# A change to a kernel

A Trainium2 kernel in raw Bass. Each change is traced through the code before it is run; then its result is given, and at the end why.

## The inputs

From the reference program:

~~~python
D_MODEL = 1024
BATCH = 1
SEQ = 512
DEPTH = 2
P_DIM = 256
D_FF = 2816
ML_HEADS = 4
ML_QK_DIM = 64
ML_V_DIM = 128
ML_CHUNK = 64
SW_Q_HEADS = 8
SW_KV_HEADS = 2
SW_HEAD_DIM = 64
WINDOW = 128
REL_BUCKETS = 32
REL_MAX_DIST = 128
EPS = 1e-6
ML_QK_W = ML_HEADS * ML_QK_DIM
ML_V_W = ML_HEADS * ML_V_DIM
SW_Q_W = SW_Q_HEADS * SW_HEAD_DIM
SW_KV_W = SW_KV_HEADS * SW_HEAD_DIM
SPLITS = (ML_QK_W, ML_QK_W, ML_V_W, ML_V_W, ML_HEADS, ML_HEADS, SW_Q_W, SW_KV_W, SW_KV_W, D_MODEL, D_MODEL)
D_IN = 2 * ML_QK_W + 2 * ML_V_W + 2 * ML_HEADS + SW_Q_W + 2 * SW_KV_W + 2 * D_MODEL
CHUNK = 128
D_MIX = D_MODEL
GMLP_HEADS = 4
GMLP_HEAD_DIM = 64
GMLP_W = GMLP_HEADS * GMLP_HEAD_DIM
SSD_HEADS = 6
SSD_HEAD_DIM = 64
SSD_W = SSD_HEADS * SSD_HEAD_DIM
SSD_GROUPS = 2
SSD_STATE = 64
SSD_CONV = 4
SSD_XBC = SSD_W + 2 * SSD_GROUPS * SSD_STATE
MLA_HEADS = 6
MLA_NOPE = 64
MLA_ROPE = 32
MLA_V = 64
MLA_W = MLA_HEADS * MLA_V
MLA_Q_RANK = 384
MLA_KV_RANK = 256
ROPE_BASE = 10000.0
def setup_inputs(seed=0):
    out = dict(first_inputs(seed))
    for name, value in second_inputs(seed + 1).items():
        if name != "x":
            out[name + "_2"] = value
    return out
def setup_inputs(seed=0):
    import zlib
    import numpy as np
    out = dict(_drawn_inputs(seed))
    spreads = {}
    factors = {'b_igate': 64.0,
     'q_norm': 6.9,
     'k_norm': 5.016,
     'sinks': 8.0,
     'ple_norm': 3.348,
     'norm_mix_g_2': 3.145,
     'gmlp_v_norm_g_2': 8.0,
     'gmlp_b_s_2': 8.0,
     'ssd_conv_b_2': 3.773,
     'ssd_norm_g_2': 18.49,
     'mla_q_norm_g_2': 8.0,
     'mla_kv_norm_g_2': 8.0,
     'norm_mlp_g_2': 2.956,
     'final_norm_g_2': 7.833,
     'ssd_d_2': 8.0}
    for name, (base, spread) in spreads.items():
        noise = np.random.default_rng([zlib.crc32(name.encode()), seed]).standard_normal(out[name].shape)
        drawn = base * np.exp(spread * noise) if base else spread * noise
        out[name] = __import__('jax').numpy.asarray(drawn.astype(out[name].dtype))
    for name, factor in factors.items():
        out[name] = (out[name] * factor).astype(out[name].dtype)
    return out
~~~

## The kernel

This version passes the check below. Parts that the changes do not touch are left out, as marked.

~~~python
from contextlib import ExitStack
import concourse.bass as bass
# ... lines 3 to 8 stand in the diff
P = 128
S = 512
D = 1024
KT = D // P
NT = S // P
# ... lines 14 to 16 left out
FT = D_FF // P
# ... lines 18 to 28 left out
HALF2 = FT2 // 2
SSD_H = 6
MLA_H = 6
MLA_D = 96
DT_COL = 1536
CQ_COL = 1542
KR_COL = 2182
MLA_SCALE = 1.0 / float(MLA_D) ** 0.5
RAW_SLOTS = 2
SPLIT_SLOTS = 4
TILE_BANKS = 4
AHEAD = SPLIT_SLOTS - 1
SLAB = 1024
B1_SLABS, B1_TILES = 192, 180
B2_SLABS, B2_TILES = 96, 88
# ... lines 44 to 50 stand in the diff
Q_MIX, Q_MLP, Q_CQ, Q_CKV, Q_SSD, Q_GV, Q_CB, Q_CW, R2 = 0, 8, 16, 19, 21, 24, 26, 31, 51
C_IDENT, C_ROT, C_DUP0, C_DUP1, C_MQS, C_MSQ, C_TRI, C_BACK = [P * n for n in range(8)]
C_SEL = C_ROT + MLA_D
CONSTS = 8 * P
TOEP = 384
TOEP_REP = P // SW_H
class Block1:
    base_slab, slabs, base_tile, tiles = 0, B1_SLABS, 0, B1_TILES
    norms, base_norm = 4, 0
class Block2:
    base_slab, slabs = 2 * B1_SLABS, B2_SLABS
    base_tile, tiles = 2 * B1_TILES, B2_TILES
# ... lines 63 to 65 left out
def at(layer, per_layer, const, i=None, step=0):
    e = const if layer is None else layer * per_layer + const
    return e if i is None else e + i * step
def program(nc, a):
    ctx = ExitStack()
# ... lines 71 to 77 stand in the diff
                offset = cursor[0]
                cursor[0] += (size + 31) // 32 * 32
            return nc.alloc_sbuf_tensor_at(name, shape, dt, offset=offset)
        def sem(name):
            return ctx.enter_context(nc.semaphore(name))
# ... lines 83 to 85 left out
        small = place("small", [P, 64])
# ... lines 87 to 97 left out
        xh = place("xh", [P, KT, S], F32R)
        xl = place("xl", [P, KT, S], F32R)
        raw = [place(f"raw{n}", [P, SLAB]) for n in range(RAW_SLOTS)]
        wh = [place(f"wh{n}", [P, SLAB], F32R) for n in range(SPLIT_SLOTS)]
        wl = [place(f"wl{n}", [P, SLAB], F32R) for n in range(SPLIT_SLOTS)]
        tmp_all = place("tmp_all", [P, 4, S])
        tmp = [tmp_all[:, n, :] for n in range(4)]
        rstd = place("rstd", [P, S])
        acc = place("acc", [P, S])
        var = place("var", [P, S])
        const = place("const", [P, CONSTS])
        ones = place("ones", [P, P])
        union = cursor[0]
        gate_h = place("gate_h", [P, KT, 8], F32R)
# ... lines 112 to 117 stand in the diff
        assert cursor[0] <= 63 * 2048 and union + 1280 <= cursor[0]
# ... lines 119 to 125 stand in the diff
            return place(name, shape, dt, offset=region + int(kb * 1024))
        hh = at_kb("hh", 0, [P, FT, S], F32R)
# ... lines 128 to 162 left out
        proj2 = at_kb("proj2", 0, [P, 18, S])
        q96 = at_kb("q96", 0, [MLA_D, MLA_H, S])
        k96 = at_kb("k96", 12, [MLA_D, MLA_H, S])
        conv = at_kb("conv", 36, [P, 5, S])
        xs_tok = at_kb("xs_tok", 46, [P, NT, 384])
        v_tok = at_kb("v_tok", 46, [P, NT, 384])
        cqh = at_kb("cqh", 52, [P, 3, S], F32R)
        cql = at_kb("cql", 58, [P, 3, S], F32R)
        ckh = at_kb("ckh", 64, [P, 2, S], F32R)
        ckl = at_kb("ckl", 68, [P, 2, S], F32R)
# ... lines 173 to 177 left out
        sd_w = at_kb("sd_w", 77, [P, 1280])
        sd_p = at_kb("sd_p", 82, [P, 1280])
# ... lines 180 to 187 stand in the diff
        out_tok = at_kb("out_tok", 32, [P, NT, D])
        assert region + 88 * 1024 <= nc.sbuf_usable_end, (region + 88 * 1024, nc.sbuf_usable_end)
        ident = const[:, C_IDENT:C_IDENT + P]
# ... lines 191 to 197 stand in the diff
        B4, B5, B6, B7 = (mb[:, n, :] for n in range(4))
        scratch = nc.dram_tensor("toeplitz_rows", [SW_H, P, TOEP], F32, kind="Internal").ap()
        names = """split_done slab_used hi_ready tile_ready tile_evacuated setup_first setup_const setup_rows setup_rel
# ... lines 201 to 207 left out
            sig_done mixed_ready p_landed p_turned pt_split sg_done kr_landed
            gelu_done gv_squared gv_ss gv_inv gv_rs gv_normed gv_turned gv_copied ws_landed ws_turned ws_copied
# ... lines 210 to 220 stand in the diff
            return at(L, B.tiles, B.base_tile + t + 1 + TILE_BANKS, i, step)
        def tiles_in(B, L, t, i=None, step=0):
            return at(L, B.tiles, B.base_tile + t + 1, i, step)
# ... lines 224 to 229 left out
        def _(sp):
            def load(B, L, n, view, src, i=None, step=0):
                need = sp.lower_val(at(L, B.slabs, B.base_slab + n + 1, i, step))
                sp.dma_start(view(raw[n % RAW_SLOTS]), src).wait_op(s.split_done, need, "sem-ge")\
                  .then_inc(raw_landed[n % RAW_SLOTS], 16)
            def as3(kt, c):
                return lambda r: r[:, 0:kt * c].rearrange("p (k c) -> p k c", k=kt)
            def cols(w, L, c0, width, i=None, step=0):
                c = c0 if i is None else i * step + c0
                sl = slice(c0, c0 + width) if i is None else bass.ds(c, width)
                return w[bass.ds(L, 1), :, sl].rearrange("l (k p) c -> p (l k) c", p=P)
# ... lines 241 to 259 left out
            with sp.Fori(0, 2) as L:
# ... lines 261 to 267 left out
                    sp.dma_start(gate_raw[:], cols(a["w_in"], L, GATE_COL, 8)).wait_op(s.gate_split, need, "sem-ge")\
# ... lines 269 to 288 left out
                for j in range(KT):
                    if j == 5:
                        need = sp.lower_val(tiles_out(Block1, L, T_FFN2 + 51))
                        sp.dma_start(p_tok[:], a["p"][bass.ds(L, 1), 0].rearrange("l (t p) c -> p (l t) c", p=P))\
                          .wait_op(s.tile_evacuated, need, "sem-ge").then_inc(s.p_landed, 16)
                    load(Block1, L, S_PLE + j, as3(KT, P), cols(a["w_ple_gate"], L, j * P, P))
                for d in range(2):
                    load(Block1, L, S_PLE + 8 + d, as3(2, S), cols(a["w_ple"], L, d * S, S))
            sp.wait_ge(s.lg_read, 16)
            sp.dma_start(rope[:], a["rope_pack"]).then_inc(s.rope_landed, 16)
# ... lines 299 to 305 stand in the diff
                        sp.dma_start(ws_raw[:], a["gmlp_w_s_2"][bass.ds(L, 1)].rearrange("l h t s -> t (l h) s"))\
                          .wait_op(s.tile_evacuated, need, "sem-ge").then_inc(s.ws_landed, 16)
                        sp.dma_start(bs_now[:], a["gmlp_b_s_2"][bass.ds(L, 1)].rearrange("l h t -> (l h) t"))\
                          .then_inc(s.small_landed, 16)
                        with nc.allow_non_contiguous_dma("parameters of a few bytes"):
                            for c, name in ((0, "ssd_dt_bias_2"), (1, "ssd_a_log_2")):
                                sp.dma_start(dt_now[:, c:c + 1], a[name][bass.ds(L, 1), :].rearrange("l h -> h l"))\
                                  .then_inc(s.small_landed, 16)
                            for half in range(2):
                                skip = a["ssd_d_2"][bass.ds(L, 1), :].rearrange("l (i two) -> l two i", two=2)[:, half, :]
                                sp.dma_start(d_skip_now[half * 64:half * 64 + 64], skip.to_broadcast([64, 3]))\
# ... lines 317 to 332 stand in the diff
                for half in range(2):
                    n0 = S2_MLP + half * 2 * HALF2
                    with sp.Fori(0, HALF2 // 4) as i:
# ... lines 336 to 343 left out
            for t in range(NT):
                sp.wait_ge(s.fin_copied, 2 * t + 2)
                sp.dma_start(a["out"][0, t * P:(t + 1) * P, :], out_tok[:, t, :]).then_inc(s.stored, 16)
            sp.wait_ge(s.stored, 16 * NT)
        @block.gpsimd
        def _(gp):
            gp.memset(ones[:], 1.0).then_inc(s.consts_ready, 1)
# ... lines 351 to 366 left out
        def _(pe):
            def take_slab(B, L, n, i=None, step=0):
                pe.wait_ge(s.split_done, at(L, B.slabs, B.base_slab + n + 1 + RAW_SLOTS, i, step))
                return wh[n % SPLIT_SLOTS], wl[n % SPLIT_SLOTS]
            def open_tile(B, L, t, i=None, step=0):
                pe.wait_ge(s.tile_evacuated, at(L, B.tiles, B.base_tile + t + 1, i, step))
                return bank[(B.base_tile + t) % TILE_BANKS]
# ... lines 374 to 379 left out
            def unit(B, L, n, t, rh, rl, i=None, step=0, tstep=None, wait_k=None, width=P, kts=KT, c0=0, pitch=P,
                     new=True, inc=1, part_ready=s.xl_ready):
                tstep = step if tstep is None else tstep
                if new:
                    take_slab(B, L, n, i, step)
                out = open_tile(B, L, t, i, tstep)
                h, l = wh[n % SPLIT_SLOTS], wl[n % SPLIT_SLOTS]
                for k in range(kts):
                    if wait_k is not None:
                        pe.wait_ge(part_ready, wait_k(k))
                    c = k * pitch + c0
                    first = pe.matmul(out[0:width, :], h[:, c:c + width], rh[:, k, :], start=k == 0, stop=False)
                    if new and k == 0:
                        first.then_inc(s.slab_used, 1)
                    pe.matmul(out[0:width, :], h[:, c:c + width], rl[:, k, :], start=False, stop=False)
                    if k < kts - 1:
                        pe.matmul(out[0:width, :], l[:, c:c + width], rh[:, k, :], start=False, stop=False)
                last = pe.matmul(out[0:width, :], l[:, c:c + width], rh[:, kts - 1, :], start=False, stop=True)
                last.then_inc(s.tile_ready, inc)
                return last
# ... lines 400 to 449 left out
            def ffn(L, k, n, t, wh_count):
# ... lines 451 to 454 left out
                for half in range(2):
                    n0, t0 = n + 2 * FT + half * (FT // 2), t + 2 * FT + 4 * half
                    def down(q, i=None):
# ... lines 458 to 461 left out
                        for kk_ in range(2):
                            kt = 2 * q + kk_ if i is None else i * 8 + (2 * q + kk_)
                            first, end = i is None and q == 0 and kk_ == 0, q == FT // 2 - 1 and kk_ == 1
                            for d in range(4):
# ... lines 466 to 469 left out
                                last = three(out, h[:, c:c + P], l[:, c:c + P], hh[:, kt, :], hl[:, kt, :], first, end,
                                             new=kk_ == 0 and d == 0)
# ... lines 472 to 527 left out
                    def values(j):
                        if j == 0 and h:
                            pe.wait_ge(s.num_sq, at(L, ML_H, h))
                        if j == 0 and not h:
                            pe.wait_ge(s.v_copied, at(L, 5, 4))
                        pe.wait_ge(s.p_ready, at(L, 16, 4 * h + j + 1))
                        o = ML_OFF[j]
                        pj = ml_p[:, o:o + S - j * P]
                        pe.matmul(B6[:, j * P:S], mv_tok[:, j, h * P:(h + 1) * P], pj, start=j == 0, stop=j == 3)
                        pe.matmul(B7[32 * h:32 * h + 32, j * P:S], ones[:, 0:32], pj, start=j == 0, stop=j == 3)\
                          .then_inc(s.pv_done, 1)
# ... lines 539 to 571 left out
            def swa(L):
# ... lines 573 to 587 left out
                for u in range(5):
# ... lines 589 to 592 left out
                    src = var[32 * u:32 * u + 32, :] if u < 4 else tmp[3][0:32, :]
# ... lines 594 to 658 left out
            def ple(L):
# ... lines 660 to 671 left out
                for j in range(KT):
                    end = j == KT - 1
                    unit(Block1, L, S_PLE + 8 + j // 4, T_PLE + KT + j, pth, ptl, kts=2, c0=(j % 4) * P, pitch=S,
                         new=j % 4 == 0, inc=3 if end else 1)
            with pe.Fori(0, 2) as L:
                ffn(L, 0, S_FFN1, T_FFN1, 0)
                first_units(Block1, L, S_IN, T_IN, 1)
                with pe.Fori(1, 3) as i:
                    for u in range(4):
                        unit(Block1, L, S_IN + u, T_IN + u, xh, xl, i, 4)
                mlstm(L)
                swa(L)
                gated(L)
# ... lines 685 to 695 stand in the diff
                pe.wait_ge(s.gv_squared, at(L, 1, 1))
                pe.wait_ge(s.inv_var, norm_no(Block2, L, 0))
                for k in range(2):
                    last = pe.matmul(B4, ones[:], gv_sq[:, k, :], start=k == 0, stop=k == 1)
# ... lines 700 to 726 left out
            def ssd(L):
# ... lines 728 to 760 left out
                for h in range(SSD_H):
# ... lines 762 to 780 left out
                    if h == SSD_H - 1:
                        pe.wait_ge(s.c_rs, at(L, 1, 1))
                        pe.wait_ge(s.abc_copied, at(L, SSD_H, SSD_H))
# ... lines 784 to 786 left out
                        last.then_inc(s.c_bc, 1)
# ... lines 788 to 795 left out
                    last.then_inc(s.y_psum, 1)
            def mla(L):
# ... lines 798 to 839 stand in the diff
                    if c >= TILE_BANKS:
                        pe.wait_ge(s.ae_ready, at(L, 24, c - TILE_BANKS + 1))
# ... lines 842 to 848 stand in the diff
                    if c >= 2:
                        pe.wait_ge(s.at_copied, at(L, 24, c - 1))
                    for j in range(n + 1):
                        last = turn(mb[:, c % 2, j * P:(j + 1) * P], prob[:, c % 4, j * P:(j + 1) * P])
                    last.then_inc(s.at_ready, 1)
                def head_out(h):
                    half = 64 * (h % 2)
                    pe.wait_ge(s.at_copied, at(L, 24, 4 * h + 4))
                    if h >= 2:
                        pe.wait_ge(s.ao_done, at(L, MLA_H, h - 1))
# ... lines 859 to 861 left out
                    last.then_inc(s.ao_ready, 1)
# ... lines 863 to 871 left out
            with pe.Fori(0, 2) as L:
# ... lines 873 to 880 left out
                for half in range(2):
                    n0, t0 = S2_MLP + half * 2 * HALF2, T2_MLP + half * (HALF2 + 8)
# ... lines 883 to 887 left out
                    for dh in range(2):
                        n1, t1 = n0 + HALF2 + 8 * dh, t0 + HALF2 + 4 * dh
                        def down(q, i=None):
# ... lines 891 to 895 left out
                            for kk_ in range(2):
                                kt = 2 * q + kk_ if i is None else i * 8 + (2 * q + kk_)
                                first, end = i is None and q == 0 and kk_ == 0, q == 7 and kk_ == 1
                                for d in range(4):
                                    if first:
                                        open_tile(B, L, t1 + d)
                                    out = bank[(B.base_tile + t1 + d) % TILE_BANKS][:]
                                    c = kk_ * S + d * P
# ... lines 904 to 910 stand in the diff
            pe.wait_ge(s.fin_y, 1)
            for c in range(2 * NT):
# ... lines 913 to 919 left out
        def _(act):
            def round_hi(B, L, n, i=None, step=0):
                act.wait_ge(raw_landed[n % RAW_SLOTS],
# ... lines 923 to 929 stand in the diff
                    if n + k + AHEAD < B.slabs:
                        round_hi(B, L, n + k + AHEAD, i, step)
            def square_half(B, L, k, half):
# ... lines 933 to 935 left out
                act.activation(tmp_all[:], x_sb[:, 4 * half:4 * half + 4, :], ACT.Square).then_inc(s.sq_ready, 1)
            def norm(B, L, k, n):
# ... lines 938 to 943 left out
                act.activation(rstd[:], var[:], ACT.Sqrt).then_inc(s.rstd_ready, 1)
# ... lines 945 to 1108 left out
            def ssd(L):
# ... lines 1110 to 1134 left out
                act.wait_ge(s.tile_evacuated, tiles_out(Block2, L, T2_IN + U_Z + 2))
                act.activation(proj2[:, 4:7, :], proj2[:, 4:7, :], ACT.Silu).then_inc(s.z_silu, 1)
                for h in range(SSD_H):
                    if h < SSD_H - 1:
                        weights(h + 1)
                    if h == 3:
                        act.wait_ge(s.tile_evacuated, tiles_out(Block2, L, T2_IN + U_C + 4))
                        act.activation(c_sq[:], proj2[:, 13:18, :], ACT.Square).then_inc(s.c_squared, 1)
                    ahead(Block2, L, S2_IN + U_C + 1 + h, 1)
                    if h == 4:
# ... lines 1145 to 1157 stand in the diff
                act.activation(tmp[0][:], tmp[0][:], ACT.Sqrt).then_inc(s.y_rs, 1)
# ... lines 1159 to 1170 stand in the diff
                    if n == 0 and h >= 2:
                        act.wait_ge(s.ao_ready, at(L, MLA_H, h - 1))
                    act.activation(prob_t[h % 2][:, 0:n + 1, n * P:(n + 1) * P],
                                   mb[:, c % 2, 0:(n + 1) * P].rearrange("p (j q) -> p j q", j=n + 1), ACT.Copy)\
                       .then_inc(s.at_copied, 1)
                for c in range(NT * MLA_H):
                    n = c % NT
                    act.wait_ge(s.am_ready, at(L, 24, c + 1))
                    if c >= 4:
                        act.wait_ge(s.at_ready, at(L, 24, c - 3))
                    w = (n + 1) * P
                    act.activation(prob[:, c % 4, 0:w], bank[c % TILE_BANKS][:, 0:w], ACT.Exp,
                                   bias=small[:, 32 + n:33 + n], scale=MLA_SCALE,
                                   accum_out=small[:, 36 + n:37 + n]).then_inc(s.ae_ready, 1)
# ... lines 1185 to 1205 left out
        def _(dve):
# ... lines 1207 to 1214 left out
            def read_tile(B, L, t, out, scale, i=None, step=0, rows=(0, P), inc=1):
                dve.wait_ge(s.tile_ready, tiles_in(B, L, t, i, step))
                r0, r1 = rows
                return dve.tensor_tensor(out, bank[(B.base_tile + t) % TILE_BANKS][r0:r1, :], scale[r0:r1, :], ALU.mult)\
                          .then_inc(s.tile_evacuated, inc)
# ... lines 1220 to 1250 left out
            def scaled_tile(B, L, k, t, out, i=None, step=0, rows=(0, P), inc=1):
                dve.wait_ge(s.rstd_ready, norm_no(B, L, k))
                return read_tile(B, L, t, out, rstd, i, step, rows, inc)
            def add_x(B, L, t, j, scale=1.0, inc=1):
                dve.wait_ge(s.tile_ready, tiles_in(B, L, t))
                dve.scalar_tensor_tensor(out=x_sb[:, j, :], in0=bank[(B.base_tile + t) % TILE_BANKS][:], scalar=scale,
                                         in1=x_sb[:, j, :], op0=ALU.mult, op1=ALU.add).then_inc(s.tile_evacuated, inc)
# ... lines 1258 to 1365 left out
            def swa(L):
# ... lines 1367 to 1415 left out
                for b in range(8):
# ... lines 1417 to 1439 left out
                    src = B6[:, 0:2 * P].rearrange("p (i q) -> p i q", i=2)
# ... lines 1441 to 1475 left out
            with dve.Fori(0, 2) as L:
# ... lines 1477 to 1480 left out
                dve.wait_ge(s.small_landed, at(L, 3 * 16, 3 * 16))
# ... lines 1482 to 1489 left out
                ffn(L, 2, par1[:, R_FFN2:R_FFN2 + KT], par1[:, R_PLE:R_PLE + KT], T_FFN2, FT)
# ... lines 1491 to 1498 stand in the diff
                dve.drain()
                dve.tensor_scalar(conv[:, k, :], proj2[:, 7 + k, :], w(3), par2[:, Q_CB + k:Q_CB + k + 1], ALU.mult,
                                  ALU.add)
# ... lines 1502 to 1507 left out
            def gmlp(L):
# ... lines 1509 to 1513 left out
                invert(tmp[0][:], B4, 1.0 / (2 * P)).then_inc(s.gv_inv, 1)
# ... lines 1515 to 1539 left out
            def ssd(L):
# ... lines 1541 to 1581 left out
                for h in range(SSD_H):
# ... lines 1583 to 1599 left out
                    elif h == 4:
                        dve.wait_ge(s.c_ss, at(L, 1, 1))
# ... lines 1602 to 1604 left out
                        dve.reciprocal(tmp[2][:], tmp[2][:]).then_inc(s.c_inv, 1)
# ... lines 1606 to 1608 left out
                    if h % 2:
                        dve.wait_ge(s.y_psum, at(L, SSD_H, h + 1))
                        if h == 1:
                            dve.wait_ge(s.z_silu, at(L, 1, 1))
                        dve.scalar_tensor_tensor(out=conv[:, tile, :], in0=conv[:, tile, :], scalar=d_skip_now[:, tile:tile + 1],
                                                 in1=mb[:, 2 + tile % 2, :], op0=ALU.mult, op1=ALU.add)
                        dve.drain()
                        dve.tensor_tensor(conv[:, tile, :], proj2[:, 4 + tile, :], conv[:, tile, :], ALU.mult)\
# ... lines 1617 to 1637 stand in the diff
                                                    scalar=par2[:, Q_SSD + k:Q_SSD + k + 1], op1=ALU.mult)
# ... lines 1639 to 1658 stand in the diff
                    dve.tensor_reduce(small[:, 40 + n:41 + n], bank[c % TILE_BANKS][:, 0:(n + 1) * P], AX.X, ALU.max)
                    dve.drain()
                    dve.tensor_scalar(small[:, 32 + n:33 + n], small[:, 40 + n:41 + n], -MLA_SCALE, None, ALU.mult)\
                       .then_inc(s.am_ready, 1)
                def normed(c):
                    n = c % NT
                    dve.wait_ge(s.ae_ready, at(L, 24, c + 1))
# ... lines 1666 to 1668 left out
                    dve.tensor_scalar(prob[:, c % 4, 0:w], prob[:, c % 4, 0:w], small[:, 44 + n:45 + n], None, ALU.mult)\
                       .then_inc(s.ap_ready, 1)
                def head_split(h):
                    half = 64 * (h % 2)
                    dve.wait_ge(s.ao_ready, at(L, MLA_H, h + 1))
                    split(xh[half:half + 64, 5 + h // 2, :], xl[half:half + 64, 5 + h // 2, :],
                          mb[half:half + 64, 2 + h % 2, :]).then_inc(s.ao_done, 1)
# ... lines 1676 to 1678 left out
                for c in range(blocks):
                    if c + 2 < blocks:
                        biggest(c + 2)
                    normed(c)
# ... lines 1683 to 1696 stand in the diff
                dve.drain()
                norm(B, L, 0, g_first)
# ... lines 1699 to 1705 left out
                for half in range(2):
                    t0 = T2_MLP + half * (HALF2 + 8)
                    with dve.Fori(0, HALF2 // 4) as i:
                        for f in range(4):
# ... lines 1710 to 1713 left out
                            dve.drain()
# ... lines 1715 to 1721 stand in the diff
            norm(Last, None, 0, None)
# ... lines 1723 to 1727 left out
            for c in range(2 * NT):
                t, side = c // 2, c % 2
                dve.wait_ge(s.fin_turned, c + 1)
                dve.tensor_copy(out_tok[:, t, side * S:(side + 1) * S], mb[:, c % 4, :]).then_inc(s.fin_copied, 1)
# ... lines 1732 to 1734 left out
def constants(np):
# ... lines 1736 to 1738 left out
    for half in range(2):
# ... lines 1740 to 1750 left out
    dist = 255 - np.arange(TOEP)
    far = 16 + (np.log(np.maximum(dist, 1) / 16) / np.log(128 / 16) * 16).astype(np.int32)
    bucket = np.where(dist < 16, dist, np.minimum(far, 31))
# ... lines 1754 to 1766 stand in the diff
        'w_ple', 'norm_mix_g_2', 'w_in_2', 'gmlp_v_norm_g_2', 'gmlp_w_s_2', 'gmlp_b_s_2', 'ssd_conv_w_2', 'ssd_conv_b_2',
        'ssd_dt_bias_2', 'ssd_a_log_2', 'ssd_d_2', 'ssd_norm_g_2', 'mla_q_norm_g_2', 'mla_w_qb_2', 'mla_kv_norm_g_2',
        'mla_w_kvb_2', 'w_out_2', 'norm_mlp_g_2', 'mlp_w1_2', 'mlp_w2_2', 'final_norm_g_2']
# ... lines 1770 to 1784 left out
~~~

## The check

Each version is built for the chip and then run in the instruction-level simulator with its race detector on. The run must end, and the outputs must be finite and agree with the reference within bounds. A version can fail by a data race, a semaphore race, a deadlock, NaN or inf, wrong values, a read of memory that it has not written, or a refusal by the build. The simulator fills memory that was never written with NaN and refuses most reads of bytes that still belong to an earlier tile. The race detector takes semaphore waits and drains, with what follows from them, as order. Queue order serves between TensorE's matmuls and transposes, except in the row-tile case below; on another engine it does not order a compute instruction's write after an earlier compute instruction's read, whatever the distance. It also counts as data races, when nothing orders them, two engines on one PSUM bank and 32-partition quadrant, reads included; two matmuls from different row tiles of one tiling mode into one bank and quadrant; and two Pool instructions in which different Q7 cores both read or both write the same 16 partitions, the cores being counted from each operand's start partition. A wait on an engine's compute instruction covers its earlier compute instructions. Most reads of SBUF or PSUM bytes last written under another tensor's name are refused, padding included.

## Change 1, to the kernel above

~~~diff
--- before.py
+++ after.py
@@ -3,6 +3,7 @@
 from concourse import mybir
 F32 = mybir.dt.float32
 F32R = mybir.dt.float32r
+BF16 = mybir.dt.bfloat16
 ALU = mybir.AluOpType
 ACT = mybir.ActivationFunctionType
 AX = mybir.AxisListType
@@ -44,7 +45,7 @@
 S_FFN1, S_IN, S_GATE, S_A, S_B, S_OUT, S_FFN2, S_PLE = 0, 66, 84, 100, 104, 108, 116, 182
 T_FFN1, T_IN, T_GATE, T_A, T_B, T_OUT, T_FFN2, T_PLE = 0, 52, 70, 86, 94, 102, 110, 162
 S2_IN, S2_QB, S2_KVB, S2_OUT, S2_MLP = 0, 18, 21, 24, 32
-T2_IN, T2_QB, T2_KVB, T2_OUT, T2_MLP = 0, 18, 24, 30, 38
+T2_IN, T2_QB, T2_KVB, T2_OUT, T2_MLP = 0, 18, 24, 31, 39
 ORDER2 = [0, 1, 2, 3, 7, 8, 9, 10, 11, 12, 4, 5, 6, 13, 14, 15, 16, 17]
 U_DT, U_Z, U_C = 9, 10, 13
 R_FFN1, R_MIX, R_FFN2, R_PLE, R_MLOUT, R_QN, R_KN, R1 = 0, 8, 16, 24, 32, 36, 37, 38
@@ -71,7 +72,7 @@
     with ctx:
         cursor = [16512]
         def place(name, shape, dt=F32, offset=None):
-            size = 4
+            size = 2 if dt == BF16 else 4
             for n in shape[1:]:
                 size *= n
             if offset is None:
@@ -112,6 +113,7 @@
         gate_l = place("gate_l", [P, KT, 8], F32R)
         gate_raw = place("gate_raw", [P, KT, 8])
         sel4 = place("sel4", [ML_H, P])
+        mask16 = place("mask16", [P, 2, P], BF16, offset=union)
         a_col = place("a_col", [P, NT, SSD_H], offset=union + 1024)
         dt_col = place("dt_col", [P, NT, SSD_H], offset=union + 1024 + 96)
         c_col = place("c_col", [P, NT, ML_H])
@@ -119,7 +121,7 @@
         cursor[0] = 63 * 2048
         bias_at = cursor[0]
         bias = place("bias", [P, SW_H, 2 * P])
-        rope = place("rope", [MLA_D, 2, S], offset=bias_at)
+        rope = place("rope", [P, S], offset=bias_at)
         region = cursor[0]
         assert region % 2048 == 0
         def at_kb(name, kb, shape, dt=F32):
@@ -180,8 +182,7 @@
         y_sq = at_kb("y_sq", 77, [P, 3, S])
         c_sq = at_kb("c_sq", 14, [P, 5, S])
         k_rot = at_kb("k_rot", 26, [P, S])
-        rot_sin = at_kb("rot_sin", 28, [P, S])
-        v_ft = at_kb("v_ft", 30, [P, 2, S])
+        swapped = [at_kb(f"swapped{n}", 28 + 2 * n, [P, S]) for n in range(2)]
         prob = at_kb("prob", 60, [P, 4, S])
         prob_t = [at_kb(f"prob_t{n}", kb, [P, NT, S]) for n, kb in ((0, 72), (1, 52))]
         y_sb = at_kb("y_sb", 16, [P, KT, S])
@@ -191,7 +192,6 @@
         dup = [const[:, c:c + P] for c in (C_DUP0, C_DUP1)]
         mask_qs = const[:, C_MQS:C_MQS + P]
         mask_sq = const[:, C_MSQ:C_MSQ + P]
-        rot96 = const[0:MLA_D, C_ROT:C_ROT + MLA_D]
         tri_st = const[:, C_TRI:C_TRI + P]
         bank = [ctx.enter_context(nc.psum_tensor(f"bank{n}", [P, S], F32)) for n in range(4)]
         mb = ctx.enter_context(nc.psum_tensor("mb", [P, 4, S], F32))
@@ -210,11 +210,12 @@
             gm_psum gm_done conv_done conv_silu z_silu xs_turned xs_copied
             dt_pre dt_log dt_rows_done dcol_turned dcol_copied cb_ready cb_copied abc_ready abc_copied sw_ready
             sp_ready y_psum y_done y_squared y_ss y_inv y_rs y_bc y_bc_read y_scaled y_rounded ssd_done
-            c_squared c_ss c_inv c_rs c_bc c_scaled c_split rope_landed small_landed rot_psum rot_read rot_done
-            kv_done key_rows vt_psum vt_copied al_ready am_ready ae_ready ap_ready at_ready at_copied ao_ready ao_done
+            c_squared c_ss c_inv c_rs c_bc c_scaled c_split rope_landed small_landed acc_made rk_psum rot_done
+            key_rows al_ready am_ready ae_ready ap_ready at_ready at_copied ao_ready ao_done
             fin_y fin_turned fin_copied stored""".split()
         sm = {n: sem(n) for n in names}
         x_landed = [sem(f"x_landed{t}") for t in range(NT)]
+        q_landed = [sem(f"q_landed{n}") for n in range(RAW_SLOTS)]
         raw_landed = [sem(f"raw_landed{n}") for n in range(RAW_SLOTS)]
         s = type("Sems", (), sm)
         def tiles_out(B, L, t, i=None, step=0):
@@ -299,7 +300,8 @@
             with sp.Fori(0, 2) as L:
                 B = Block2
                 w_in = a["w_in_2"]
-                view = lambda c0, c1: (lambda r: r[:, 0:KT * MLA_D].rearrange("p (k c) -> p k c", k=KT)[:, :, c0:c1])
+                def part(kt, c, c0, c1):
+                    return lambda r: r[:, 0:kt * c].rearrange("p (k c) -> p k c", k=kt)[:, :, c0:c1]
                 for u, tile in enumerate(ORDER2):
                     if u == 4:
                         need = sp.lower_val(at(L, B.tiles, B.base_tile + TILE_BANKS))
@@ -317,16 +319,31 @@
                                   .then_inc(s.small_landed, 16)
                     if u == U_DT:
                         with nc.allow_non_contiguous_dma("six columns"):
-                            load(B, L, S2_IN + u, view(0, SSD_H), cols(w_in, L, DT_COL, SSD_H))
-                            sp.dma_start(view(64, MLA_D)(raw[(S2_IN + u) % RAW_SLOTS]), cols(w_in, L, KR_COL, 32))\
-                              .then_inc(s.kr_landed, 16)
+                            load(B, L, S2_IN + u, part(KT, P, 0, SSD_H), cols(w_in, L, DT_COL, SSD_H))
+                            for c, w0, width in ((64, KR_COL, 32), (96, KR_COL + 16, 16), (112, KR_COL, 16)):
+                                sp.dma_start(part(KT, P, c, c + width)(raw[(S2_IN + u) % RAW_SLOTS]),
+                                             cols(w_in, L, w0, width)).then_inc(s.kr_landed, 16)
                     else:
                         c0 = tile * P if tile < 12 else CQ_COL + (tile - 13) * P
                         load(B, L, S2_IN + u, as3(KT, P), cols(w_in, L, c0, P))
-                for u in range(3):
-                    load(B, L, S2_QB + u, as3(3, 2 * MLA_D), cols(a["mla_w_qb_2"], L, u * 2 * MLA_D, 2 * MLA_D))
-                for u in range(3):
-                    load(B, L, S2_KVB + u, as3(2, 2 * P), cols(a["mla_w_kvb_2"], L, u * 2 * P, 2 * P))
+                with nc.allow_non_contiguous_dma("sixteen columns"):
+                    for u in range(3):
+                        load(B, L, S2_QB + u, part(3, 2 * P, 0, MLA_D), cols(a["mla_w_qb_2"], L, 2 * u * MLA_D, MLA_D))
+                        for c, w0, width in ((96, 80, 16), (112, 64, 16), (P, MLA_D, MLA_D), (P + 96, MLA_D + 80, 16),
+                                             (P + 112, MLA_D + 64, 16)):
+                            sp.dma_start(part(3, 2 * P, c, c + width)(raw[(S2_QB + u) % RAW_SLOTS]),
+                                         cols(a["mla_w_qb_2"], L, 2 * u * MLA_D + w0, width))\
+                              .then_inc(q_landed[(S2_QB + u) % RAW_SLOTS], 16)
+                for u, (h0, heads, c0) in enumerate(((0, 6, 0), (0, 3, 64), (3, 3, 64))):
+                    w = a["mla_w_kvb_2"][bass.ds(L, 1)].rearrange("l (k p) (h c) -> p (l k) h c", p=P, c=P)
+                    for k in range(2):
+                        dst = lambda r: r[:, k * heads * 64:(k + 1) * heads * 64].rearrange("p (h c) -> p h c", c=64)
+                        src = w[:, k, h0:h0 + heads, c0:c0 + 64]
+                        if k == 0:
+                            load(B, L, S2_KVB + u, dst, src)
+                        else:
+                            sp.dma_start(dst(raw[(S2_KVB + u) % RAW_SLOTS]), src)\
+                              .then_inc(q_landed[(S2_KVB + u) % RAW_SLOTS], 16)
                 with sp.Fori(0, 2) as i:
                     for j in range(4):
                         load(B, L, S2_OUT + j, as3(KT, P), cols(a["w_out_2"], L, j * P, P, i, 4 * P), i, 4)
@@ -685,11 +702,10 @@
                 ffn(L, 2, S_FFN2, T_FFN2, FT)
                 ple(L)
             def more_in2(L, u):
-                wide = MLA_D if u == U_DT else P
-                unit(Block2, L, S2_IN + u, T2_IN + u, xh, xl, width=wide, pitch=wide)
+                unit(Block2, L, S2_IN + u, T2_IN + u, xh, xl)
             def query_unit(L, h):
-                unit(Block2, L, S2_QB + h // 2, T2_QB + h, cqh, cql, kts=3, width=MLA_D, c0=(h % 2) * MLA_D,
-                     pitch=2 * MLA_D, new=h % 2 == 0)
+                unit(Block2, L, S2_QB + h // 2, T2_QB + h, cqh, cql, kts=3, c0=(h % 2) * P, pitch=2 * P,
+                     new=h % 2 == 0)
             def gmlp(L):
                 for u in range(4, 6):
                     more_in2(L, u)
@@ -798,42 +814,46 @@
                 B = Block2
                 for h in range(4, MLA_H):
                     query_unit(L, h)
-                pe.wait_ge(s.rope_landed, 16)
-                pe.wait_ge(s.c_scaled, at(L, 1, 1))
-                pe.matmul(B5[0:MLA_D, :], rot96, proj2[0:MLA_D, 12, :], start=True, stop=True).then_inc(s.rot_psum, 1)
                 pe.wait_ge(s.y_squared, at(L, 1, 1))
                 for half, k in ((0, 0), (64, 2)):
                     out = B7[half:half + 64, :]
                     pe.matmul(out, ones[:, 0:64], y_sq[:, k, :], start=True, stop=False)
                     last = pe.matmul(out, ones[half:half + 64, 0:64], y_sq[half:half + 64, 1, :], start=False, stop=True)
                 last.then_inc(s.y_ss, 1)
-                def key_value_unit(h):
-                    unit(B, L, S2_KVB + h // 2, T2_KVB + h, ckh, ckl, kts=2, c0=(h % 2) * P, pitch=2 * P, new=h % 2 == 0)
-                for h in range(3):
-                    key_value_unit(h)
+                for i in range(3):
+                    unit(B, L, S2_KVB, T2_KVB + i, ckh, ckl, kts=2, c0=i * P, pitch=3 * P, new=i == 0)
+                pe.wait_ge(s.c_scaled, at(L, 1, 1))
+                pe.wait_ge(s.acc_made, at(L, 1, 1))
+                for t in range(NT):
+                    last = pe.matmul(B4[:, t:t + 1], tmp[2][64:65, t * P:(t + 1) * P], ones[64:65, 0:1], start=True, stop=True)
+                last.then_inc(s.rk_psum, 1)
+                def values(part):
+                    n = S2_KVB + 1 + part
+                    take_slab(B, L, n)
+                    h, l = wh[n % SPLIT_SLOTS], wl[n % SPLIT_SLOTS]
+                    for t in range(NT):
+                        if part == 0:
+                            open_tile(B, L, T2_KVB + 3 + t)
+                        out = bank[(B.base_tile + T2_KVB + 3 + t) % TILE_BANKS][:, part * 192:part * 192 + 192]
+                        for k in range(2):
+                            c, tok = k * 192, slice(t * P, (t + 1) * P)
+                            first = pe.matmul(out, ckh[:, k, tok], h[:, c:c + 192], start=k == 0, stop=False)
+                            if t == 0 and k == 0:
+                                first.then_inc(s.slab_used, 1)
+                            pe.matmul(out, ckh[:, k, tok], l[:, c:c + 192], start=False, stop=False)
+                            last = pe.matmul(out, ckl[:, k, tok], h[:, c:c + 192], start=False, stop=k == 1)
+                        if part:
+                            last.then_inc(s.tile_ready, 1)
+                values(0)
                 pe.wait_ge(s.y_rs, at(L, 1, 1))
                 for g in range(2):
                     last = pe.matmul(mb[:, 2 + g, :], const[:, C_IDENT + 64 * g:C_IDENT + 64 * g + 1].to_broadcast([P, P]),
                                      tmp[0][:], start=True, stop=True)
                 last.then_inc(s.y_bc, 1)
-                for h in range(MLA_H):
-                    if h + 3 < MLA_H:
-                        key_value_unit(h + 3)
-                    if h == 0:
-                        pe.wait_ge(s.y_bc_read, at(L, 1, 1))
-                    pe.wait_ge(s.tile_evacuated, tiles_out(B, L, T2_QB + h))
-                    pe.wait_ge(s.rot_read, at(L, 1 + MLA_H, max(1, h)))
-                    pe.matmul(mb[0:MLA_D, 2 + (h + 1) % 2, :], rot96, q96[:, h, :], start=True, stop=True)\
-                      .then_inc(s.rot_psum, 1)
-                    pe.wait_ge(s.kv_done, at(L, MLA_H, h + 1))
-                    if h >= 2:
-                        pe.wait_ge(s.vt_copied, at(L, MLA_H, h - 1))
-                    for t in range(NT):
-                        last = pe.matmul(mb[:, h % 2, t * 64:(t + 1) * 64], v_ft[64:P, h % 2, t * P:(t + 1) * P],
-                                         const[64:P, C_IDENT + 64:C_IDENT + P], start=True, stop=True)
-                    last.then_inc(s.vt_psum, 1)
-                pe.wait_ge(s.rot_done, at(L, 1 + MLA_H, 1 + MLA_H))
-                pe.wait_ge(s.vt_copied, at(L, MLA_H, MLA_H))
+                values(1)
+                pe.wait_ge(s.rot_done, at(L, 2, 2))
+                pe.wait_ge(s.tile_evacuated, tiles_out(B, L, T2_KVB + 6))
+                pe.wait_ge(s.y_bc_read, at(L, 1, 1))
                 pe.wait_ge(s.key_rows, at(L, 1, 1))
                 def logits(c):
                     h, n = c // NT, c % NT
@@ -842,7 +862,8 @@
                     out = bank[c % TILE_BANKS]
                     pe.matmul(out[:, 0:(n + 1) * P], q96[:, h, n * P:(n + 1) * P], k96[:, h, 0:(n + 1) * P],
                               start=True, stop=False)
-                    pe.matmul(out[:, n * P:(n + 1) * P], ident, mask_qs, start=False, stop=True).then_inc(s.al_ready, 1)
+                    pe.matmul(out[:, n * P:(n + 1) * P], mask16[:, 0, :], mask16[:, 1, :], start=False, stop=True)\
+                      .then_inc(s.al_ready, 1)
                 def turned(c):
                     n = c % NT
                     pe.wait_ge(s.ap_ready, at(L, 24, c + 1))
@@ -904,7 +925,7 @@
                                     last = three(out, h[:, c:c + P], l[:, c:c + P], hh[:, kt, :], hl[:, kt, :],
                                                  first, end, new=kk_ == 0 and d == 0)
                                     if end:
-                                        last.then_inc(s.tile_ready, 3 if half and dh and d == 3 else 1)
+                                        last.then_inc(s.tile_ready, 2 if half and dh and d == 3 else 1)
                         for q in range(8):
                             down(q)
             sum_squares(Last, None, 0)
@@ -923,7 +944,11 @@
                             at(L, 8 * B.slabs, 8 * (B.base_slab + n - n % 2) + 16, i, 8 * step))
                 act.wait_ge(s.slab_used, at(L, B.slabs, B.base_slab + n + 1, i, step))
                 if B is Block2 and n == S2_IN + U_DT:
-                    act.wait_ge(s.kr_landed, at(L, 16, 16))
+                    act.wait_ge(s.kr_landed, at(L, 3 * 16, 3 * 16))
+                if B is Block2 and i is None and S2_QB <= n < S2_OUT:
+                    beside = [5 if m < S2_KVB else 1 for m in range(S2_QB, S2_OUT)]
+                    k = n - S2_QB
+                    act.wait_ge(q_landed[n % RAW_SLOTS], at(L, 16 * sum(beside[k % 2::2]), 16 * sum(beside[k % 2:k + 1:2])))
                 act.activation(wh[n % SPLIT_SLOTS][:], raw[n % RAW_SLOTS][:], ACT.Copy).then_inc(s.hi_ready, 1)
             def ahead(B, L, n, count, i=None, step=0):
                 for k in range(count):
@@ -1145,13 +1170,12 @@
                         act.wait_ge(s.c_inv, at(L, 1, 1))
                         act.activation(tmp[2][:], tmp[2][:], ACT.Sqrt).then_inc(s.c_rs, 1)
                 act.wait_ge(s.c_bc, at(L, 1, 1))
-                act.activation(acc[:], B4, ACT.Copy)
                 act.activation(var[:], B5, ACT.Copy).then_inc(s.c_scaled, 1)
             def mla(L):
                 act.wait_ge(s.y_done, at(L, 3, 3))
                 act.activation(y_sq[:], conv[:, 0:3, :], ACT.Square).then_inc(s.y_squared, 1)
                 ahead(Block2, L, S2_QB + 2, 1)
-                act.wait_ge(s.rot_done, at(L, 1 + MLA_H, 1))
+                act.wait_ge(s.rot_done, at(L, 2, 1))
                 act.activation(k96[64:MLA_D, :, :], k_rot[64:MLA_D, None, :].to_broadcast([32, MLA_H, S]), ACT.Copy)\
                    .then_inc(s.key_rows, 1)
                 act.wait_ge(s.y_inv, at(L, 1, 1))
@@ -1159,12 +1183,15 @@
                 act.wait_ge(s.y_scaled, at(L, 1, 1))
                 act.activation(xh[:, 2:5, :], tmp_all[:, 1:4, :], ACT.Copy).then_inc(s.y_rounded, 1)
                 ahead(Block2, L, S2_KVB, 2)
-                for h in range(MLA_H):
-                    act.wait_ge(s.vt_psum, at(L, MLA_H, h + 1))
-                    act.activation(v_tok[:, :, h * 64:h * 64 + 64], mb[:, h % 2, 0:NT * 64].rearrange("p (t c) -> p t c", t=NT),
-                                   ACT.Copy).then_inc(s.vt_copied, 1)
-                    if h == 0:
-                        ahead(Block2, L, S2_KVB + 2, 1)
+                ahead(Block2, L, S2_KVB + 2, 1)
+                act.wait_ge(s.rk_psum, at(L, 1, 1))
+                act.activation(small[:, 56:56 + NT], B4[:, 0:NT], ACT.Copy)
+                act.drain()
+                for t in range(NT):
+                    n = T2_KVB + 3 + t
+                    act.wait_ge(s.tile_ready, tiles_in(Block2, L, n))
+                    act.activation(v_tok[:, t, :], bank[(Block2.base_tile + n) % TILE_BANKS][:, 0:6 * 64], ACT.Copy,
+                                   scale=small[:, 56 + t:57 + t]).then_inc(s.tile_evacuated, 1)
                 def copied(c):
                     h, n = c // NT, c % NT
                     act.wait_ge(s.at_ready, at(L, 24, c + 1))
@@ -1491,8 +1518,7 @@
                 ple(L)
             def more_in2(L, u):
                 tile = ORDER2[u]
-                rows = (0, MLA_D) if u == U_DT else (0, P)
-                scaled_tile(Block2, L, 0, T2_IN + u, proj2[rows[0]:rows[1], tile, :], rows=rows)
+                scaled_tile(Block2, L, 0, T2_IN + u, proj2[:, tile, :])
             def convolve(L, k):
                 more_in2(L, 4 + k)
                 w = lambda tap: par2[:, Q_CW + 5 * tap + k:Q_CW + 5 * tap + k + 1]
@@ -1617,21 +1643,40 @@
                            .then_inc(s.y_done, 1)
             def mla(L):
                 B = Block2
-                dve.wait_ge(s.c_scaled, at(L, 1, 1))
+                dve.wait_ge(s.rope_landed, 16)
+                dve.wait_ge(s.c_bc, at(L, 1, 1))
+                dve.tensor_tensor(acc[:], B4, rope[:], ALU.mult).then_inc(s.acc_made, 1)
+                dve.drain()
+                rows, again = slice(64, MLA_D), slice(MLA_D, P)
+                def query(h):
+                    t, other = T2_QB + h, swapped[h % 2]
+                    src = bank[(B.base_tile + t) % TILE_BANKS]
+                    dve.wait_ge(s.tile_ready, tiles_in(B, L, t))
+                    dve.tensor_tensor(other[rows, :], src[again, :], acc[again, :], ALU.mult)
+                    dve.tensor_tensor(q96[:, h, :], src[0:MLA_D, :], acc[0:MLA_D, :], ALU.mult).then_inc(s.tile_evacuated, 1)
+                    dve.drain()
+                    dve.tensor_tensor(q96[rows, h, :], q96[rows, h, :], other[rows, :], ALU.add)
                 for h in range(4):
-                    read_tile(B, L, T2_QB + h, q96[:, h, :], acc, rows=(0, MLA_D))
-                rows = slice(64, MLA_D)
-                dve.wait_ge(s.rot_psum, at(L, 1 + MLA_H, 1))
-                dve.tensor_tensor(rot_sin[rows, :], B5[rows, :], rope[rows, 1, :], ALU.mult).then_inc(s.rot_read, 1)
-                dve.tensor_tensor(k_rot[rows, :], proj2[rows, 12, :], rope[rows, 0, :], ALU.mult)
-                dve.drain()
-                dve.tensor_tensor(k_rot[rows, :], k_rot[rows, :], rot_sin[rows, :], ALU.add).then_inc(s.rot_done, 1)
+                    query(h)
+                dve.tensor_tensor(k_rot[rows, :], proj2[rows, 12, :], rope[rows, :], ALU.mult)
+                dve.drain()
+                dve.tensor_tensor(swapped[0][rows, :], proj2[again, 12, :], rope[again, :], ALU.mult)
+                dve.drain()
+                dve.tensor_tensor(k_rot[rows, :], k_rot[rows, :], swapped[0][rows, :], ALU.add).then_inc(s.rot_done, 1)
                 dve.wait_ge(s.y_ss, at(L, 1, 1))
                 dve.tensor_scalar(tmp[0][:], B7, 1.0 / 192, EPS, ALU.mult, ALU.add)
                 dve.drain()
                 dve.reciprocal(tmp[0][:], tmp[0][:]).then_inc(s.y_inv, 1)
                 for h in range(4, MLA_H):
-                    read_tile(B, L, T2_QB + h, q96[:, h, :], acc, rows=(0, MLA_D))
+                    query(h)
+                dve.wait_ge(s.c_scaled, at(L, 1, 1))
+                for i in range(3):
+                    t = T2_KVB + i
+                    src = bank[(B.base_tile + t) % TILE_BANKS]
+                    dve.wait_ge(s.tile_ready, tiles_in(B, L, t))
+                    dve.tensor_tensor(k96[0:64, 2 * i, :], src[0:64, :], var[0:64, :], ALU.mult)
+                    dve.tensor_tensor(k96[0:64, 2 * i + 1, :], src[64:P, :], var[64:P, :], ALU.mult)\
+                       .then_inc(s.tile_evacuated, 1)
                 dve.wait_ge(s.y_bc, at(L, 1, 1))
                 for k, scale in ((0, B6), (2, B7), (1, tmp[0][:])):
                     last = dve.scalar_tensor_tensor(out=tmp[1 + k][:], in0=conv[:, k, :], in1=scale, op0=ALU.mult,
@@ -1639,20 +1684,10 @@
                     if k == 2:
                         last.then_inc(s.y_bc_read, 1)
                 dve.drain().then_inc(s.y_scaled, 1)
-                for h in range(MLA_H):
-                    t = T2_KVB + h
-                    src = bank[(B.base_tile + t) % TILE_BANKS]
-                    dve.wait_ge(s.tile_ready, tiles_in(B, L, t))
-                    if h >= 2:
-                        dve.wait_ge(s.vt_psum, at(L, MLA_H, h - 1))
-                    dve.tensor_tensor(k96[0:64, h, :], src[0:64, :], var[0:64, :], ALU.mult)
-                    dve.tensor_tensor(v_ft[64:P, h % 2, :], src[64:P, :], var[64:P, :], ALU.mult).then_inc(s.tile_evacuated, 1)
-                    dve.drain().then_inc(s.kv_done, 1)
-                    rotate(L, h)
-                    if h == 0:
-                        dve.wait_ge(s.y_rounded, at(L, 1, 1))
-                        dve.tensor_tensor(xl[:, 2:5, :], tmp_all[:, 1:4, :], xh[:, 2:5, :].bitcast(F32), ALU.subtract)\
-                           .then_inc(s.ssd_done, 1)
+                dve.drain().then_inc(s.rot_done, 1)
+                dve.wait_ge(s.y_rounded, at(L, 1, 1))
+                dve.tensor_tensor(xl[:, 2:5, :], tmp_all[:, 1:4, :], xh[:, 2:5, :].bitcast(F32), ALU.subtract)\
+                   .then_inc(s.ssd_done, 1)
                 def biggest(c):
                     n = c % NT
                     dve.wait_ge(s.al_ready, at(L, 24, c + 1))
@@ -1683,14 +1718,10 @@
                     if c >= NT and c % NT == 1:
                         head_split(c // NT - 1)
                 head_split(MLA_H - 1)
-            def rotate(L, h):
-                dve.wait_ge(s.rot_psum, at(L, 1 + MLA_H, h + 2))
-                dve.tensor_tensor(rot_sin[0:MLA_D, :], mb[0:MLA_D, 2 + (h + 1) % 2, :], rope[:, 1, :], ALU.mult)\
-                   .then_inc(s.rot_read, 1)
-                dve.tensor_tensor(q96[:, h, :], q96[:, h, :], rope[:, 0, :], ALU.mult)
-                dve.drain()
-                dve.tensor_tensor(q96[:, h, :], q96[:, h, :], rot_sin[0:MLA_D, :], ALU.add).then_inc(s.rot_done, 1)
-                dve.drain()
+            dve.wait_ge(s.setup_const, 2 * 16)
+            dve.tensor_copy(mask16[:, 0, :], ident)
+            dve.tensor_copy(mask16[:, 1, :], mask_qs)
+            dve.drain()
             with dve.Fori(0, 2) as L:
                 B = Block2
                 dve.tensor_copy(par2[:], p2[:, bass.ds(L * R2, R2)])
@@ -1715,7 +1746,7 @@
                             j = i * 4 + f
                             split(hh[:, j, :], hl[:, j, :], tb[:]).then_inc(s.hidden_ready, 1)
                     for j in range(KT):
-                        add_x(B, L, t0 + HALF2 + j, j, inc=3 if half and j == KT - 1 else 1)
+                        add_x(B, L, t0 + HALF2 + j, j, inc=2 if half and j == KT - 1 else 1)
                         if half and j == 3:
                             dve.tensor_copy(g_first, first_gains[:, bass.ds(L * KT + 3 * KT, KT)])
                             first_half(B, L, B.norms, g_first)
@@ -1754,13 +1785,11 @@
     inside = (dist >= 0) & (dist < P)
     onehot = ((np.arange(32)[:, None] == bucket[None, :]) & inside[None, :]).astype(np.float32)
     onehot = np.concatenate([onehot, np.where(inside, 0.0, NEG).astype(np.float32)[None, :]])
-    rope = np.zeros((MLA_D, 2, S), np.float32)
-    rope[:, 0] = 1.0
+    rope = np.ones((P, S), np.float32)
     inv_freq = np.power(np.float32(10000.0), -np.arange(16, dtype=np.float32) / np.float32(16))
     ang = np.arange(S, dtype=np.float32)[:, None] * inv_freq[None, :]
-    for part in (64, 80):
-        rope[part:part + 16, 0] = np.cos(ang).T
-        rope[part:part + 16, 1] = np.sin(ang).T
+    rope[64:80] = rope[80:96] = np.cos(ang).T
+    rope[96:112], rope[112:P] = -np.sin(ang).T, np.sin(ang).T
     return {"const_pack": pack, "sel4": sel4, "onehot": onehot, "rope_pack": rope}
 _INS = ['x', 'p', 'ffn1_norm', 'ffn1_wi', 'ffn1_wo', 'mix_norm', 'w_in', 'b_igate', 'b_fgate', 'ml_out_norm', 'q_norm',
         'k_norm', 'sinks', 'rel_bias', 'w_a', 'w_b', 'w_out', 'ffn2_norm', 'ffn2_wi', 'ffn2_wo', 'ple_norm', 'w_ple_gate',
~~~

### Trace

1. The hunks in order.
 - BF16 is added, and `place` sizes it at 2 bytes.
 - `T2_OUT` and `T2_MLP` go up by one, because KVB now has 7 tiles.
 - `mask16` is placed at `union`; `rope` becomes `[P, S]`; `swapped` takes 28 and 30 KB in place of `rot_sin` and `v_ft`; `rot96` is removed.
 - Semaphores `acc_made`, `rk_psum` and `q_landed` are added, while `rot_psum`, `rot_read`, `kv_done`, `vt_*` go.
 - SP loads the DT slab in 4 parts, each QB slab in 6 and each KVB slab in 2.
 - PE: full-width units, new key and value tiles, a 1-row transpose of `tmp[2]`, bf16 mask matmul, last inc 3→2.
 - ACT: waits on the extra loads; the `acc` copy leaves; `v_tok` is evacuated with a scale.
 - DVE: `acc = B4*rope`, `query`, the key tiles, and the mask copy before block 2's loop.
 - The `rope` constant is rewritten.

2. Tile counts. KVB runs from 24 to 30, so OUT is 31 (8 tiles) and MLP is 39. Previously the last increment was 3, rounding 38+... up to 88. Each MLP half has HALF2+8 tiles, so the old total was 38 + 2·HALF2 + 16 = 86 with HALF2 = 16, and the +2 extra gave 88. Now 87 plus 1 extra is 88, and `inc=2` gives that on both PE and DVE. B2_TILES agrees.

3. Bank phase. Does a tile shift break any bank use? Banks are `(base_tile + t) % 4`, with base 360. QB tiles 18..23 use banks 2,3,0,1,2,3. Key tiles 24..26 use 0,1,2. Value tiles 27..30 use 3,0,1,2. Each opens at `tile_evacuated >= base_tile + t + 1`, the release of tile t-4 under the preset of TILE_BANKS. Logits then use banks 0..3 after `tiles_out(B, L, T2_KVB + 6)`, the last value tile. OUT tiles start at 31, bank 3; the logits banks must be free by then, and head outputs that precede OUT follow every exp. That holds.

4. Part 0 and part 1 of `values`. Tile t holds two accumulation groups in columns 0:192 and 192:384 of one bank. Part 0 finishes with `stop=k == 1` for all four tiles before part 1 starts with `start=True`. The Trainium skill's PSUM page says such a start clears the bits over the bank and leaves the data, so part 0 results remain. Only part 1 increments `tile_ready`, once per t. ACT reads 384 columns after it. Between these PE work goes to `mb`, other banks. `h[:, c:c+192]` with c = k·192 matches the load `k*heads*64` for 3 heads. Moving size 192, stationary 128 tokens: legal.

5. KVB slab 0. It has 6 heads × 64 = 384 columns per k; the PE reads `c0=i*P, pitch=3P`, so c = k·384 + i·128, which is heads 2i and 2i+1. Rows 0..63 are head 2i, 64..127 head 2i+1. DVE writes `k96[0:64, 2i+1]` from `src[64:P]` and `var[64:P]`. One PSUM and one SBUF input, shifted output partitions; `k96` lies on 96 partitions. The passing head_split shifts partitions likewise. `dst` lambdas bind k, heads late but are called inside the same iteration. That closes.

6. Load counts on `q_landed`. RAW_SLOTS = 2. S2_QB = 18, so n = 18,19,20 (5 each) and 21,22,23 (1 each). Slot parity: n=18 slot 0, k=0. `beside = [5,5,5,1,1,1]`. For k even: per-layer sum beside[0::2] = 5+5+1 = 11; SP increments slot 0 by 5 (18), 5 (20), 1 (22) = 11. For k odd: 5+1+1 = 7, and SP gives 19:5, 21:1, 23:1 = 7. Partial sums: k=2 gives 10; k=3 `beside[1:4:2]` = 6. Correct.
 Can a later slab's increments satisfy an earlier wait? The extra DMAs follow a `load` which waits on `split_done` for the slot, so the earlier slab's copy was already done. The extras for n+2 are issued in SP order after that wait. Closed. `kr_landed` gets 3·16 per layer, waited at `at(L, 48, 48)`.

7. Unwritten columns. The DT unit is now 128 wide: columns 0:6 dt, 64:96 kr, 96:112 and 112:128 swapped. Columns 6:64 are stale from an earlier raw slab of the same name, 1024 wide, written. Old code had the same gap; finite. The QB part: 0:96, 96:112, 112:128, P..P+96, P+96.., P+112..: all 256 of each k, three k's = 768 ≤ 1024. The ACT copy reads the whole slab with older data after. Fine. The swap: w0 = 80 goes to 96 and w0 = 64 goes to 112, so row 96+i holds x[80+i], multiplied by -sin, to be added to row 64+i; row 112+i holds x[64+i]·sin, added to row 80+i. Right for rotate-half. For kr: KR_COL+16 to 96, KR_COL to 112. Right.

8. `proj2[:, tile, :]` for `tile = 12` now covers 128 rows; `proj2` is `[P, 18, S]`, so its width exists. Block 2 reads `proj2[again, 12]` in DVE itself, with the writer earlier on DVE and many drains between.

9. PSUM/SBUF operand starts. `other[rows] = src[again]*acc[again]` has output at partition 64 and inputs at 96, one PSUM and one SBUF. 32 partitions: a start at 96 spans 32, and 64 spans 32. `q96[:, h]` is 96 rows from 0. `swapped[0][rows] = proj2[again]*rope[again]`: both SBUF, same start. `k_rot` added to `swapped[0][rows]`: both 64. Legal.

10. `swapped` reuse hazards. query(h) writes `swapped[h%2]`; h+2 overwrites after drains in query(h+1), which follow the add of h. After query(3), `k_rot = ...` then `drain`, then `swapped[0]` write; query(2)'s add is older than query(3)'s drain. query(4) writes `swapped[0]` after the drain beside `tmp[0]`, and the k_rot add precedes it. Closed. Region 28..32 KB: `proj2` spans 0..36 KB, slots 14 and 15; `c_sq` is at 14..24 and `k_rot` at 26. Slots 13..17 (26..36 KB) are the c_q and c_kv tiles. Are they consumed? They are split to `cqh`/`ckh` before the PE's query units, whose `tile_ready` precedes these writes; `c_sq` Square is ACT, ordered through `c_squared` to `c_ss` to DVE. But `q96` occupies 0..12 KB and `k96` 12..24 KB, where `proj2[:, 12]` sits at 24..26. Now `k96[0:64]` at 12..24 overlaps `c_sq` 14..24, whose PE readers precede `c_ss`. Closed. `q96` at 0..12 overlays `proj2[4:7]` (z at 8..14): DVE reads z in the final `y_done` multiply, on DVE before; a write after read on DVE needs a wait or an explicit drain, and `dve.drain()` after `acc` precedes query(0). `k96` 12..14 is z too, later still.

11. `acc`. Formerly ACT wrote `acc` and DVE read it. Now DVE reads B4 after `c_bc`, which ACT also reads? ACT now reads only B5, another bank. `acc`'s earlier readers include last iteration's DVE and PE uses; block 1 users precede by long chains. PE then writes B4 for the transpose after `acc_made`. `tmp[2][64:65]`: row of the c rstd. B4 and B5 came from broadcasting two selects of `tmp[2]`; row 64 for `ckv`, plausibly matching `y`'s pattern (`64 * g`); the c_bc lines are left out. ACT's `tmp[2]` write precedes `c_rs`, waited on by PE. DVE writes `tmp[1+k]` for k=1 as `tmp[2]` after `y_bc`, which PE issues after `rk_psum`'s matmuls; so the read of `tmp[2]` precedes it. `tmp_all` slots 1..3 agree.

12. B4 columns: four starts, each clears bits in the bank but not data. Stationary `tmp[2][64:65, 128]`, K=1 at row 64, moving `ones[64:65, 0:1]`. Both fp32. ACT reads B4[:,0:4] after `rk_psum`, into `small[:, 56:60]`. Later B4 writes (`turned` at c%2 = 0) come after PE waits `tile_evacuated` of value tiles, which ACT raises after that read. ACT drains before using `small`. Row tile 64 into B4, versus neighbours: the preceding KVB matmuls go to other banks and the following ones likewise.

13. Deadlock test. PE needs `acc_made`, which DVE raises at the start of mla after `rope_landed`. PE's key units 24, 25 need tiles 20, 21 evacuated: done by query(2), query(3). Tile 26 needs query(4). DVE query(4) comes after `y_ss`, issued by PE before. PE value tile 27 needs query(5); tiles 28..30 need key tiles by DVE, which wait only `c_scaled` and `tile_ready`. PE then waits `y_rs` (ACT after `y_inv`), fine. DVE waits `y_bc` after its keys; PE gives it after `values(0)`. ACT: `key_rows` waits `rot_done` 1, `y_scaled` from DVE, then `ahead(KVB, 2)` rounds S2_KVB+AHEAD = 24, 25; and `ahead(Block2, S2_QB+2,1)` rounds slab 23. PE `values(0)` needs slab 22, `values(1)` slab 23. Slab 23 = n 20+3 is rounded before `y_rs` once `slab_used` of 20 allows; it is before `rot_done`. `split_done` for 22 and 23 comes from DVE's side.

14. Who raises `split_done`? The lo split is in left-out lines; `split_done` counts slabs. Inside printed DVE `mla`, neither the removed nor the added code has such a call, so another engine (Pool lines are left out) does it, unaffected by this order.

15. `rope` aliases `bias`: `[P, S]` at `bias_at`, 2 KB, smaller than the former. `rope` loads after `lg_read`. `mask16` at `union`: 2·128·2 = 512 bytes, under `union + 1024` where `a_col` starts. But `union` is also where `gate_h` sits: `gate_h` is `[P, KT, 8]`, 8·8·4 = 256 bytes, then `gate_l` 256, so `mask16` covers exactly `gate_h` and `gate_l`. The DVE copy to `mask16` stands before the second `with dve.Fori(0, 2)`: the one with `par2`, after block 1's loop, so the gates are dead by then. Does DVE's write follow PE's reads of `gate_h`? Block 1's later `tile_ready` waits order it. No block 2 tensor is known inside 0..1024 of the union apart from the left-out lines; `a_col` and `dt_col` begin at 1024 and 1120.

16. `mask16` values: identity is exact; `mask_qs` in bf16 is a large negative constant, rounded harmlessly. PE's first read follows `tile_evacuated`/`rot_done`, both raised by or after DVE, and the DVE drain. An fp32 accumulation group mixing a bf16 matmul in the same bank is legal in PSUM, output fp32. `setup_const` at 32: DVE's wait closes the load of `mask_qs`.

17. `rot_done`: 2 per layer. First by the k_rot add, second by `drain().then_inc`, after the `q96` adds and `k96` keys. PE waits at 2 before logits. `y_bc_read` is waited too before `mb` 2,3 reuse. `v_tok` at 46..52 overlays `xs_tok`; its PE readers ended before `y_psum`, reaching ACT through `y_done`. `v_tok` readers on PE: `head_out` waits `at_copied`, and `tile_evacuated` covers the copy.

18. `small_landed`, `copied` and `prob_t[1]` at 52..60 overlay `cqh`, `cql`: PE's query units are over. `prob` at 60..68 and `prob_t[0]` 72.. overlay `ckh` 64..68 for slot 2,3: exp writes follow `am_ready`, after logits, hence after `values(1)`. `prob_t[0]` at 72..80 overlays `y_sq` 77..83, read by PE before `y_ss`. Closed.

19. Weighing. No step produced a certain fault. The riskiest accesses are the two groups per value bank, closed by part 0 ending before part 1's `start`, and `mask16` over the gate buffers, closed by its place after block 1's loop. The left-out `c_bc` lines leave the meaning of rows 96..127 of B4 and row 64 of `tmp[2]` unprinted. The forecast is a pass.

Verdict before the run: it passes the check (chance of passing: 72 in 100).

### Result

The version passed the check. It also gave the right result on a Trainium2 chip.

## Why change 1 passed

A near version failed with a semaphore race:

~~~text
SemaphoreRace: Activation (I-10353) waits for semaphore $228 q_landed >= 80, which can be met by SP (I-1156) (incremented it to 16), SP (I-1161) (incremented it to 32), SP (I-1166) (incremented it to 48), SP (I-1171) (incremented it to 64), SP (I-1176) (incremented it to 80) and also by SP (I-1171) (incremented it to 64), SP (I-1176) (incremented it to 80), SP (I-1188) (incremented it to 96), SP (I-1193) (incremented it to 112), SP (I-1198) (incremented it to 128): on hardware the wait may pass after either.
~~~

From that version to this one:

~~~diff
--- before.py
+++ after.py
@@ -211,9 +211,10 @@
             dt_pre dt_log dt_rows_done dcol_turned dcol_copied cb_ready cb_copied abc_ready abc_copied sw_ready
             sp_ready y_psum y_done y_squared y_ss y_inv y_rs y_bc y_bc_read y_scaled y_rounded ssd_done
-            c_squared c_ss c_inv c_rs c_bc c_scaled c_split rope_landed small_landed q_landed acc_made rk_psum rot_done
+            c_squared c_ss c_inv c_rs c_bc c_scaled c_split rope_landed small_landed acc_made rk_psum rot_done
             key_rows al_ready am_ready ae_ready ap_ready at_ready at_copied ao_ready ao_done
             fin_y fin_turned fin_copied stored""".split()
         sm = {n: sem(n) for n in names}
         x_landed = [sem(f"x_landed{t}") for t in range(NT)]
+        q_landed = [sem(f"q_landed{n}") for n in range(RAW_SLOTS)]
         raw_landed = [sem(f"raw_landed{n}") for n in range(RAW_SLOTS)]
         s = type("Sems", (), sm)
@@ -332,5 +333,6 @@
                                              (P + 112, MLA_D + 64, 16)):
                             sp.dma_start(part(3, 2 * P, c, c + width)(raw[(S2_QB + u) % RAW_SLOTS]),
-                                         cols(a["mla_w_qb_2"], L, 2 * u * MLA_D + w0, width)).then_inc(s.q_landed, 16)
+                                         cols(a["mla_w_qb_2"], L, 2 * u * MLA_D + w0, width))\
+                              .then_inc(q_landed[(S2_QB + u) % RAW_SLOTS], 16)
                 for u, (h0, heads, c0) in enumerate(((0, 6, 0), (0, 3, 64), (3, 3, 64))):
                     w = a["mla_w_kvb_2"][bass.ds(L, 1)].rearrange("l (k p) (h c) -> p (l k) h c", p=P, c=P)
@@ -341,5 +343,6 @@
                             load(B, L, S2_KVB + u, dst, src)
                         else:
-                            sp.dma_start(dst(raw[(S2_KVB + u) % RAW_SLOTS]), src).then_inc(s.q_landed, 16)
+                            sp.dma_start(dst(raw[(S2_KVB + u) % RAW_SLOTS]), src)\
+                              .then_inc(q_landed[(S2_KVB + u) % RAW_SLOTS], 16)
                 with sp.Fori(0, 2) as i:
                     for j in range(4):
@@ -943,8 +946,8 @@
                 if B is Block2 and n == S2_IN + U_DT:
                     act.wait_ge(s.kr_landed, at(L, 3 * 16, 3 * 16))
-                if B is Block2 and i is None and S2_QB <= n < S2_KVB:
-                    act.wait_ge(s.q_landed, at(L, 18 * 16, 5 * 16 * (n - S2_QB + 1)))
-                if B is Block2 and i is None and S2_KVB <= n < S2_OUT:
-                    act.wait_ge(s.q_landed, at(L, 18 * 16, 15 * 16 + 16 * (n - S2_KVB + 1)))
+                if B is Block2 and i is None and S2_QB <= n < S2_OUT:
+                    beside = [5 if m < S2_KVB else 1 for m in range(S2_QB, S2_OUT)]
+                    k = n - S2_QB
+                    act.wait_ge(q_landed[n % RAW_SLOTS], at(L, 16 * sum(beside[k % 2::2]), 16 * sum(beside[k % 2:k + 1:2])))
                 act.activation(wh[n % SPLIT_SLOTS][:], raw[n % RAW_SLOTS][:], ACT.Copy).then_inc(s.hi_ready, 1)
             def ahead(B, L, n, count, i=None, step=0):
~~~

The change most easily breaks where it adds DMAs beside a slab's `load`. The ACT rounding must wait for all parts of its own slab and let no other slab's parts stand in for them. Five extra DMAs accompany each QB slab and one each KVB slab, and `RAW_SLOTS = 2` lets two slabs be in flight.

The near version counted them all on one `s.q_landed`. Its message says `q_landed >= 80` can be met by SP I-1156 to I-1176, or by I-1171, I-1176, I-1188, I-1193 and I-1198. These are likely the five extras of the first QB slab, and a mix with three of the next slab's. The wait could then pass with parts of the first slab not landed.

`q_landed[(S2_QB + u) % RAW_SLOTS]` gives each slot its own counter. The next user of that slot starts with a `load` that waits on `split_done`, so its extras, issued after it on SP, cannot arrive before the earlier slab was rounded and split. ACT's thresholds are 80, 160 and 176 on slot 0 and 80, 96 and 112 on slot 1, the sums that SP gives per layer.

The deciding rule is in the message. The Trainium skill's DMA page says the same: one semaphore per in-flight slot, not one per stream.

The trace in hindsight. The forecast was right. Step 6 decided it: slot parity, totals 11 and 7, and `split_done` ahead of the next extras of a slot. Step 19 instead ranked the value banks and `mask16` as riskiest, though step 6 had closed the place where the near version failed.

Step 18 is false in "`small_landed`, `copied` and `prob_t[1]` at 52..60 overlay `cqh`, `cql`": `small_landed` is a semaphore and `copied` a function; only `prob_t[1]` is a buffer there. It is also false there that `prob_t[0]` overlays `ckh`: `prob_t[0]` starts at 72 KB and `ckh` ends at 68 KB.

Step 5 is false in "The passing head_split shifts partitions likewise": `head_split` reads `mb[half:half + 64, ...]` and writes `xh[half:half + 64, ...]`, the same partitions, so it is no precedent for the shift from `src[64:P]` to `k96[0:64]`. Step 13 says that `split_done` for slabs 22 and 23 comes from DVE's side; no printed line supports this, and step 14 contradicts it.

Step 11 (row 64 of `tmp[2]`), step 14 (who raises `split_done`), step 15 (other tenants of the union) and step 16 (the mask's values) rested on left-out lines or a guess. The pass settles these doubts for the checker, and the right result on the chip supports them.

To carry over. Where a change splits a slab's load into extra DMAs, and a wait counts the parts of one slab alone while another slab's can be in flight, check that the semaphore counting them is separate for each slab that can be in flight, and that the slot's next extras are issued only after the earlier slab's wait has passed, or after the parts that this wait counts have landed.
